# A change to a kernel

A Trainium2 kernel in Tile. Each change is traced through the code before it is run; then its result is given, and at the end why.

## The inputs

From the reference program:

~~~python
D_MODEL = 1024
BATCH = 1
SEQ = 1024
DEPTH = 1
D_MIX = D_MODEL
D_MLSTM = D_MIX // 2
N_MLSTM_HEADS = 4
MLSTM_HEAD_DIM = D_MLSTM // N_MLSTM_HEADS
D_NA = D_MIX - D_MLSTM
N_NA_HEADS = 8
NA_HEAD_DIM = D_NA // N_NA_HEADS
GRID_W = 64
WIN_H_MAX = 8
WIN_W = 16
CHUNK = 128
CONV_W = 3
N_GATE = 4 * N_MLSTM_HEADS
D_FF = 4 * D_MODEL
D_PLE = 256
RMS_EPS = 1e-6
SPLITS = (D_MLSTM, D_MLSTM, D_MLSTM, D_MLSTM, N_GATE, D_NA, D_NA, D_NA)
D_IN_PROJ = sum(SPLITS)
kernel_name = "hybrid_mlstm_natten_block"
_first_inputs = setup_inputs
_narrow_inputs = setup_inputs
~~~

The reference program's inputs, by name, type and shape:

~~~text
x: float32 [1, 1024, 1024]
p: float32 [1, 1, 1024, 256]
norm1_g: float32 [1, 1024]
w_in: float32 [1, 1024, 3600]
conv_w: float32 [1, 3, 1024]
conv_b: float32 [1, 1024]
gate_b: float32 [1, 16]
mlstm_norm_g: float32 [1, 4, 128]
q_norm_g: float32 [1, 8, 64]
k_norm_g: float32 [1, 8, 64]
rpb: float32 [1, 8, 15, 31]
w_out: float32 [1, 1024, 1024]
norm2_g: float32 [1, 1024]
w_ff1: float32 [1, 1024, 4096]
w_ff2: float32 [1, 4096, 1024]
ple_norm_g: float32 [1, 1024]
w_ple_gate: float32 [1, 1024, 1024]
w_ple_up: float32 [1, 256, 1024]
~~~

## The kernel

This version passes the check below. Parts that the changes do not touch are left out, as marked.

~~~python
import numpy as np
import concourse.bacc as _bacc
import concourse.bass as bass
import concourse.tile as tile
from concourse import mybir
from concourse._compat import with_exitstack
from concourse.bass_utils import run_bass_kernel_spmd
F32 = mybir.dt.float32
F32R = mybir.dt.float32r
AF = mybir.ActivationFunctionType
ALU = mybir.AluOpType
PSUM = bass.MemoryType.PSUM
DRAM = bass.MemoryType.DRAM
P = 128
T = 1024
D = 1024
KT = 8
NFILL = 1
NB0 = 3
LAG = 3
FINI = 2
TBJ = (0, 2, 4, 6)
MKEEP = 1
GMC = (0, 2, 3, 4, 5)
FF = 4096
NEG = -1.0e30
EPS = 1e-6
KC0 = (0, 8, 24, 40)
KW = (24, 32, 32, 24)
V_G1, V_G2, V_G3, V_CW, V_CB, V_QG, V_KG = 0, 8, 16, 24, 48, 56, 60
NVEC = 64
C_ID, C_TF, C_TB, C_MF, C_MB, C_BLK, C_CM = 0, 128, 256, 384, 512, 640, 768
NCON = 768 + sum(KW)
@with_exitstack
def tile_block(ctx, tc, xT, pT, w_in, w_out, w_ff1, w_ff2, w_gate, w_up, vecs, gate_b, ng, rpbp, con,
               outT, dbg=None):
    nc = tc.nc
    dbg = dbg or {}
    V, S, G, TE = nc.vector, nc.scalar, nc.gpsimd, nc.tensor
    def dump(name, ap):
        if name in dbg:
            nc.sync.dma_start(dbg[name], ap)
    cp = ctx.enter_context(tc.tile_pool(name="cp", bufs=1))
    big = ctx.enter_context(tc.tile_pool(name="big", bufs=1))
    wp_ctx = tc.tile_pool(name="wp", bufs=2)
    wp = wp_ctx.__enter__()
    dr = ctx.enter_context(tc.tile_pool(name="dr", bufs=1, space=DRAM))
    pmm = ctx.enter_context(tc.tile_pool(name="pmm", bufs=3, space=PSUM))
    def utile(name):
        return big.tile([P, T], F32R, tag="u", bufs=16, name=name)
    def utile32(name):
        return big.tile([P, T], F32, tag="u", bufs=16, name=name)
    def htile(name):
        return big.tile([P, T], F32, tag="h", bufs=8, name=name)
    def mmps(name):
        return pmm.tile([P, 512], F32, tag="mm", name=name)
    vec = cp.tile([P, NVEC], F32, name="vec")
    x_raw = {}
    def vcol(off, j):
        return vec[:, off + j : off + j + 1]
    cn = cp.tile([P, NCON], F32, name="cn")
    ident = cn[:, C_ID : C_ID + P]
    blk = cn[:, C_BLK : C_BLK + P]
    ones = cp.tile([P, P], F32, name="ones")
    V.memset(ones, 1.0)
    epsc = cp.tile([P, 1], F32, name="epsc")
    V.memset(epsc, EPS)
    mhalf = cp.tile([P, 64], F32, name="mhalf")
    V.memset(mhalf, -0.5)
    qgs = cp.tile([P, 4], F32, name="qgs")
    Rb = cp.tile([P, T], F32, name="Rb")
    vd = dr.tile([T, 512], F32, name="vd")
    ogd = dr.tile([T, 512], F32, name="ogd")
    nvd = dr.tile([T, 512], F32, name="nvd")
    qnd = [dr.tile([P, T], F32, name=f"qnd{t}") for t in range(8)]
    upd = [dr.tile([P, T], F32, name=f"upd{e}") for e in range(8)]
    mqd = [dr.tile([P, T], F32, name=f"mqd{t}") for t in range(8)]
    zd = [dr.tile([P, FF // 256, T], F32, name=f"zd{i}") for i in range(3)]
    zd.append(dr.tile([P, FF // 256, 512], F32, name="zd3"))
    Md = dr.tile([P, P], F32, name="Md")
    rnd = [dr.tile([16, P], F32, name=f"rnd{t}") for t in range(8)]
    tabI = [dr.tile([P, 15 * KW[cb]], F32, name=f"tabI{cb}") for cb in range(4)]
    tabU = [dr.tile([P, 15 * KW[cb]], F32, name=f"tabU{cb}") for cb in range(4)]
    last_lo = [None]
    def split(pool, raw, n, tag, name, bufs=None, act_hi=True, lo_eng=None):
        hi = pool.tile([P, n], F32R, tag=tag + "h", name=name + "h", bufs=bufs)
        lo = pool.tile([P, n], F32R, tag=tag + "l", name=name + "l", bufs=bufs)
        if act_hi:
            S.activation(hi, raw, AF.Copy)
        else:
            V.tensor_copy(hi, raw)
        last_lo[0] = (lo_eng or V).tensor_tensor(lo, raw, hi.bitcast(F32), op=ALU.subtract).ins
        return hi, lo
    def load_w(src, kt, n, name, pool=None, tag="w", act_hi=True):
        pool = pool or wp
        raw = pool.tile([P, kt * n], F32, tag=tag + "r", name=name + "r", bufs=3)
        nc.sync.dma_start(raw.rearrange("p (k n) -> p k n", n=n), src)
        hi, lo = split(pool, raw, kt * n, tag, name, act_hi=act_hi)
        v = lambda t: t.rearrange("p (k n) -> p k n", n=n)
        return v(hi), v(lo)
    def wview(w, k0, k1, c0, c1):
        return w[k0 * P : k1 * P, c0:c1].rearrange("(k p) n -> p k n", p=P)
    def passes(ahi, alo, bhi, blo):
        return ((ahi, bhi), (ahi, blo), (alo, bhi))
    def sumsq_to_rstd(acc, cols, name):
        n = len(cols)
        ps = mmps(name + "ps")
        for i in range(n):
            TE.matmul(ps[:, i : i + 1], acc[:, i * P : (i + 1) * P], ones[:, 0:1], start=True, stop=True)
        ms = cp.tile([P, KT], F32, tag="ms", name=name + "ms", bufs=2)
        V.tensor_scalar(ms[:, :n], ps[:, :n], 1.0 / D, EPS, op0=ALU.mult, op1=ALU.add)
        rs = cp.tile([P, KT], F32, tag="rs", name=name + "rs", bufs=2)
        G.tensor_tensor(rs[:, :n], ms[:, :n], mhalf[:, :n], op=ALU.pow)
        return rs
    def bcast_rstd(rs, cols, name, ps_=None):
        for i0 in range(0, len(cols), 4):
            pr = (ps_ or mmps)(f"{name}R{i0}")
            for i in range(i0, i0 + 4):
                TE.matmul(pr[:, (i - i0) * P : (i - i0 + 1) * P], rs[:, i : i + 1].broadcast_to([P, P]), ident,
                          start=True, stop=True)
            S.activation(Rb[:, cols[i0] * P : (cols[i0] + 4) * P], pr, AF.Copy)
    def sw_blocks(j, h1, h2, g1, g2, ta, tb, alloc, B, own):
        def block(nm, src, g):
            hi, lo = alloc(nm, j)
            if g is None:
                S.activation(hi, src, AF.Copy)
                V.tensor_tensor(lo, src, hi.bitcast(F32), op=ALU.subtract)
            else:
                S.activation(hi, src, AF.Copy, scale=g)
                V.scalar_tensor_tensor(lo, src, g, hi.bitcast(F32), op0=ALU.mult, op1=ALU.subtract)
            B[nm, j] = hi, lo
        b11, b12, b21, b22 = h1[:, 0:512], h1[:, 512:], h2[:, 0:512], h2[:, 512:]
        d1, t3, t2, t4 = ta[:, 0:512], ta[:, 512:], tb[:, 0:512], tb[:, 512:]
        if own:
            block("11", b11, g1)
            block("21", b21, g2)
        S.activation(t3, b12, AF.Copy, scale=g1)
        V.scalar_tensor_tensor(t3, b22, g2, t3, op0=ALU.mult, op1=ALU.subtract)
        V.scalar_tensor_tensor(t2, b11, g1, t3, op0=ALU.mult, op1=ALU.add)
        if own:
            block("22", b22, g2)
        block("t2", t2, None)
        G.tensor_tensor(d1, b12, b11, op=ALU.subtract)
        block("t3", t3, None)
        block("t1", d1, g1)
        V.scalar_tensor_tensor(t4, b21, g2, t2, op0=ALU.mult, op1=ALU.subtract)
        block("t4", t4, None)
    def sw_prep(nm, srcs, s1, E_):
        raw = []
        for f in range(2):
            r = wp.tile([P, T], F32, tag="wr", name=f"{nm}_{f}r", bufs=3)
            nc.sync.dma_start(r.rearrange("p (k n) -> p k n", n=P), srcs[f])
            raw.append(r)
        a11, a12, a21, a22 = raw[0][:, 0:512], raw[0][:, 512:], raw[1][:, 0:512], raw[1][:, 512:]
        w = {}
        def put(t_, n, names, x_):
            hi, lo = split(wp, t_, n, "w", f"{nm}_{x_}")
            v = lambda y_: y_.rearrange("p (s k n) -> p s k n", k=4, n=P)
            for i, y_ in enumerate(names):
                w[y_] = v(hi)[:, i], v(lo)[:, i]
        put(raw[0], T, ("11", "12"), "a")
        E_.tensor_tensor(s1, a21, a22, op=ALU.add)
        E_.tensor_tensor(a21, a11, a21, op=ALU.subtract)
        E_.tensor_tensor(a11, s1, a11, op=ALU.subtract)
        E_.tensor_tensor(a12, a12, a11, op=ALU.subtract)
        put(raw[0], T, ("s2", "s4"), "b")
        put(raw[1], T, ("s3", "22"), "c")
        w["ins"] = last_lo[0]
        put(s1, 512, ("s1",), "d")
        return w
    def sw_prods(nm, w, B, z, part, ps_):
        def prod(an, bn):
            ps = ps_(f"{nm}_{an}_{bn}")
            for j in range(4):
                for i, (x_, y_) in enumerate(passes(w[an][0][:, j], w[an][1][:, j], *B[bn, j])):
                    TE.matmul(ps, x_, y_, start=j == 0 and i == 0, stop=j == 3 and i == 2)
            return ps
        add = lambda o, a, b: V.tensor_tensor(o, a, b, op=ALU.add)
        c11, c12, c21, u2 = z[0][:, 0:512], z[0][:, 512:], z[1][:, 0:512], z[1][:, 512:]
        if part == 0:
            S.activation(u2, prod("11", "11"), AF.Copy)
            add(c11, u2, prod("12", "21"))
            add(u2, u2, prod("s2", "t2"))
        else:
            add(c12, u2, prod("s4", "22"))
            add(u2, u2, prod("s3", "t3"))
            add(c21, u2, prod("22", "t4"))
            p5 = prod("s1", "t1")
            add(c12, c12, p5)
            add(u2, u2, p5)
    nps = [0]
    def ps_mix(pool, tag):
        def ps_(name):
            nps[0] += 1
            return mmps(name) if nps[0] % 8 in (5, 6, 7) else pool.tile([P, 512], F32, tag=tag, name=name)
        return ps_
    uhi, ulo = [], []
    gates = cp.tile([P, KT, 16], F32, name="gates")
    gk = {n: cp.tile([P, 64], F32, name=n) for n in ("aa", "MP", "wpv", "wj", "enm")}
    pj_ctx = tc.tile_pool(name="pj", bufs=2)
    pj = pj_ctx.__enter__()
    ngb = pj.tile([P, 512], F32, name="ngb", bufs=1)
    gbb = pj.tile([P, 16], F32, name="gbb", bufs=1)
    m0p_ctx = tc.tile_pool(name="m0p", bufs=5, space=PSUM)
    m0p = m0p_ctx.__enter__()
    def tok_proj(c0, nm, evac, steps=None):
        ws = [load_w(wview(w_in, k, k + 4, c0, c0 + 256), 4, 256, f"{nm}_{k}") for k in (0, 4)]
        return (steps or tok_steps)(ws, nm, evac)
    def tok_steps(ws, nm, evac):
        for j in range(KT):
            js = slice(j * P, (j + 1) * P)
            ps = mmps(f"{nm}p{j}")
            for k in range(KT):
                wh, wl = ws[k // 4]
                for i, (a, b) in enumerate(passes(uhi[k][:, js], ulo[k][:, js], wh[:, k % 4], wl[:, k % 4])):
                    TE.matmul(ps[:, :256], a, b, start=k == 0 and i == 0, stop=k == KT - 1 and i == 2)
            t_ = pj.tile([P, 256], F32, tag="B", name=f"{nm}t{j}", bufs=3)
            evac(t_, ps[:, :256], j)
            yield
    def tok_halves(ws, nm, evac):
        pss = [(mmps(f"{nm}p{j}") if j > 4 else m0p.tile([P, 512], F32, tag="m0", name=f"{nm}p{j}"))[:, :256] for j in range(KT)]
        for k in range(KT):
            wh, wl = ws[k // 4]
            for j in range(KT):
                js = slice(j * P, (j + 1) * P)
                ps = pss[j]
                for i, (a, b) in enumerate(passes(uhi[k][:, js], ulo[k][:, js], wh[:, k % 4], wl[:, k % 4])):
                    TE.matmul(ps, a, b, start=k == 0 and i == 0, stop=k == KT - 1 and i == 2)
                if k == KT - 1:
                    evac(pj.tile([P, 256], F32, tag="B", name=f"{nm}t{j}", bufs=3), ps, j)
            yield
    def proj_o(q, steps=None):
        cs = slice(q * 256, (q + 1) * 256)
        def evac(t_, ps, j):
            S.activation(t_, ps, AF.Sigmoid, scale=rs1[:, j : j + 1])
            V.tensor_tensor(t_, t_, ngb[:, cs], op=ALU.mult)
            nc.sync.dma_start(ogd[j * P : (j + 1) * P, cs], t_)
        return tok_proj(1536 + q * 256, f"o{q}", evac, steps)
    def proj_nv(q):
        def evac(t_, ps, j):
            S.activation(t_, ps, AF.Copy, scale=rs1[:, j : j + 1])
            nc.sync.dma_start(nvd[j * P : (j + 1) * P, q * 256 : (q + 1) * 256], t_)
        return tok_proj(3088 + q * 256, f"nv{q}", evac)
    with tc.tile_pool(name="m0", bufs=2) as m0:
        acc = wp.tile([P, T], F32, tag="wl", name="acc")
        def tm_weights(g, interleave=None):
            n = 256 + 16 * (g == 0)
            hi = m0.tile([P, KT, n], F32R, tag="tmh", name=f"tm{g}h")
            lo = m0.tile([P, KT, n], F32R, tag="tml", name=f"tm{g}l")
            def put(ks, cs, raw):
                S.activation(hi[:, ks, cs], raw, AF.Copy)
                V.tensor_tensor(lo[:, ks, cs], raw, hi[:, ks, cs].bitcast(F32), op=ALU.subtract)
            for k in range(0, KT, 2):
                raw = wp.tile([P, 2, 256], F32, tag="wr", name=f"tm{g}r{k}", bufs=3)
# ... lines 255 to 259 left out
                if k == 0 and g == 0:
                    raw = wp.tile([P, KT, 16], F32, tag="wr", name="tmgr", bufs=3)
# ... lines 262 to 264 left out
        def load_x(k):
            xr = wp.tile([P, T], F32, tag="wh", name=f"xr{k}")
# ... lines 267 to 272 left out
            else:
                sq = wp.tile([P, T], F32, tag="wl", name=f"sq{k}")
                S.activation(sq, xr, AF.Square)
                (V if k % 3 == 0 else G).tensor_tensor(acc, acc, sq, op=ALU.add)
            uhi.append(h)
            ulo.append(l)
        pu = {}
        uph = m0.tile([P, 2, T], F32R, tag="tmh", name="uph")
        upl = m0.tile([P, 2, T], F32R, tag="tml", name="upl")
        for k in range(2):
            prw, urw = (wp.tile([P, T], F32, tag="wr", name=f"{nm}raw{k}", bufs=3) for nm in "pu")
            ph = m0.tile([P, T], F32R, tag="uph", name=f"p{k}h")
            pl = m0.tile([P, T], F32R, tag="upl", name=f"p{k}l")
# ... lines 286 to 295 left out
        for e in range(8):
            up = htile(f"up{e}")
            es = slice(e * P, (e + 1) * P)
            for hf in range(2):
                hs = slice(hf * 512, (hf + 1) * 512)
                ps = m0p.tile([P, 512], F32, tag="m0", name=f"up{e}_{hf}")
                for k in range(2):
                    (wh, wl), (ph, pl) = pu["u", k], pu["p", k]
                    for i, (a, b) in enumerate(passes(wh[:, es], wl[:, es], ph[:, hs], pl[:, hs])):
                        TE.matmul(ps, a, b, start=k == 0 and i == 0, stop=k == 1 and i == 2)
                S.activation(up[:, hs], ps, AF.Copy)
            ups.append(up)
        g0w = tm_weights(0, interleave=load_x)
        for e in range(8):
            nc.gpsimd.dma_start(upd[e], ups[e])
        nc.sync.dma_start(cn, con)
        nc.sync.dma_start(ngb, ng.broadcast_to([P, 512]))
        nc.sync.dma_start(gbb, gate_b.broadcast_to([P, 16]))
        tus = [htile(f"tus{i}") for i in range(2)]
        for t_ in tus:
# ... lines 316 to 318 left out
        def tm_mm(ps, n, k, w, j, first, last):
            js = slice(j * P, (j + 1) * P)
            for i, (a, b) in enumerate(passes(uhi[k][:, js], ulo[k][:, js], w[0][:, k], w[1][:, k])):
                TE.matmul(ps[:, :n], a, b, start=first and i == 0, stop=last and i == 2)
        def tm_evac(g, j, ps):
            r = rs1[:, j : j + 1]
            S.activation(vt[j][:, g * 256 : g * 256 + 256], ps[:, 0:256], AF.Copy, scale=r)
            if g == 0:
                V.scalar_tensor_tensor(gates[:, j, :], ps[:, 256:272], r, gbb, op0=ALU.mult, op1=ALU.add)
            else:
                nc.scalar.dma_start(vd[j * P : (j + 1) * P, :], vt[j])
        def tables(cb):
# ... lines 331 to 334 left out
            for h in range(8):
                src = bass.AP(rpbp.tensor, rpbp.offset + h * 15 * 47 + c_off, [[1, 16], [47, 15], [1, kw]])
                nc.scalar.dma_start(tu[h * 16 : (h + 1) * 16], src)
            V.tensor_tensor(tu, tu, cn[:, None, co : co + kw].broadcast_to([P, 15, kw]), op=ALU.add)
            nc.gpsimd.dma_start(tabU[cb], tu.rearrange("p a b -> p (a b)"))
            V.memset(tu[:, 0:3], NEG)
            V.memset(tu[:, 11:15], NEG)
            nc.gpsimd.dma_start(tabI[cb], tu.rearrange("p a b -> p (a b)"))
        pss = [m0p.tile([P, 512], F32, tag="m0", name=f"tmp0_{j}") for j in range(5)]
        pss += [mmps(f"tmp0_{j}") for j in (5, 6)]
        for k in range(KT):
            for j in range(7):
                tm_mm(pss[j], 272, k, g0w, j, k == 0, k == KT - 1)
        rs1 = sumsq_to_rstd(acc, range(KT), "n1")
        pss.append(mmps("tmp0_7"))
        for k in range(KT):
            tm_mm(pss[7], 272, k, g0w, 7, k == 0, k == KT - 1)
        g1w = tm_weights(1)
        for j in range(8):
            tm_evac(0, j, pss[j])
        bcast_rstd(rs1, range(KT), "n1", lambda n_: m0p.tile([P, 512], F32, tag="m0", name=n_))
        o0 = proj_o(0, tok_halves)
        for j in range(KT):
            ps = m0p.tile([P, 512], F32, tag="m0", name=f"tmp1_{j}")
            for k in range(KT):
                tm_mm(ps, 256, k, g1w, j, k == 0, k == KT - 1)
            tm_evac(1, j, ps)
            if j in TBJ:
                tables(TBJ.index(j))
        dump("rs1", rs1)
        dump("gates", gates)
    def run(it, n=None):
        for i, _ in enumerate(it):
            if n is not None and i == n - 1:
                return
    qk_m, na, B1 = {}, {}, {}
    with tc.tile_pool(name="pq", bufs=1) as pq:
        psq = ps_mix(m0p, "m0")
        def t_alloc(nm, j):
            t_ = pq.tile([P, 2, 512], F32R, tag="b", bufs=16, name=f"u{nm}_{j}")
            return t_[:, 0], t_[:, 1]
        def t_blocks(j):
            xs = []
            for s in range(2):
                k = j + 4 * s
                xs.append(htile(f"x{k}"))
                nc.sync.dma_start(xs[s], xT[k * P : (k + 1) * P, :])
                for h_ in range(2):
                    hs = slice(h_ * 512, (h_ + 1) * 512)
                    B1[f"{s + 1}{h_ + 1}", j] = uhi[k][:, hs], ulo[k][:, hs]
            sw_blocks(j, xs[0], xs[1], vcol(V_G1, j), vcol(V_G1, j + 4), htile(f"ta{j}"), htile(f"tb{j}"), t_alloc, B1, False)
        def qk_prep(c):
            pr, na_ = c // 2, c % 2
            cols = [(2064 if na_ else 0) + 512 * i + pr * P for i in range(2)]
            s1 = pq.tile([P, 512], F32, tag="s1", name=f"s1q_{c}")
            return sw_prep(f"wq{c}", [wview(w_in, 0, 8, c0, c0 + P) for c0 in cols], s1, V if c == 0 else G)
        def finish_m(h, z):
            for isk in range(2):
                t, r = 2 * h + isk, z[isk]
                G.tensor_tensor(r, r, Rb, op=ALU.mult)
                ct = isk * 4 + h
                y = htile(f"mqk{t}")
                S.activation(y, r, AF.Identity, scale=vcol(V_CW, ct * 3 + 1), bias=vcol(V_CB, ct))
                V.scalar_tensor_tensor(y[:, 1:T], r[:, 0 : T - 1], vcol(V_CW, ct * 3), y[:, 1:T], op0=ALU.mult, op1=ALU.add)
                V.scalar_tensor_tensor(y[:, 0 : T - 1], r[:, 1:T], vcol(V_CW, ct * 3 + 2), y[:, 0 : T - 1], op0=ALU.mult, op1=ALU.add)
                S.activation(r, y, AF.Sigmoid)
                if isk:
                    S.activation(y, y, AF.Copy, scale=P ** -0.5)
                G.tensor_tensor(y, y, r, op=ALU.mult)
                if h >= MKEEP:
                    nc.scalar.dma_start(mqd[t], y)
                else:
                    qk_m[t] = y
        def finish_n(pr, z):
            for isk in range(2):
                t, r = 2 * pr + isk, z[isk]
                G.tensor_tensor(r, r, Rb, op=ALU.mult)
                nc.scalar.dma_start(qnd[t], r)
                sq = htile(f"nsq{t}")
                S.activation(sq, r, AF.Square)
                na[t] = sq
        def na_ssq(t):
            sq = na[t]
            pss = mmps(f"ns{t}")
            for c in range(8):
                TE.matmul(pss[:, c:16:8], sq[:, c * P : (c + 1) * P], blk[:, 0:P:64], start=True, stop=True)
            ms = cp.tile([P, 16], F32, tag="nms", name=f"nms{t}", bufs=2)
            V.tensor_scalar(ms, pss[:, 0:16], 1.0 / 64, EPS, op0=ALU.mult, op1=ALU.add)
            G.tensor_tensor(ms, ms, mhalf[:, 0:16], op=ALU.pow)
            na[t] = ms
        def na_store(t):
            pst = mmps(f"nt{t}")
            TE.transpose(pst[:16, 0:P], na[t], ident)
            rT = pj.tile([16, P], F32, tag="nrT", name=f"nrT{t}", bufs=1)
            V.tensor_copy(rT, pst[:16, 0:P])
            nc.sync.dma_start(rnd[t], rT)
        def gate_math():
            sc_ = htile("gsc")
            g5 = gates.rearrange("p c (d t h) -> p d t h c", d=2, t=2)
            lf = sc_[0:P, 0:64].rearrange("p (d h c) -> p d h c", d=2, h=4)
            ab = sc_[0:P, 64:128].rearrange("p (d h c) -> p d h c", d=2, h=4)
            wv_ = sc_[0:P, 128:192].rearrange("p (d h c) -> p d h c", d=2, h=4)
            rc_ = sc_[0:P, 192:256].rearrange("p (d h c) -> p d h c", d=2, h=4)
            for d_ in range(2):
                V.tensor_copy(lf[:, d_], g5[:, d_, 1])
            V.scalar_tensor_tensor(ab, lf, -1.0, lf, op0=ALU.mult, op1=ALU.max)
            S.activation(ab, ab, AF.Exp, scale=-1.0)
            V.tensor_scalar(wv_, ab, 1.0, None, op0=ALU.add)
            V.reciprocal(rc_.rearrange("p d h c -> p (d h c)"), wv_.rearrange("p d h c -> p (d h c)"))
            e2 = sc_[0:P, 256:320].rearrange("p (d h c) -> p d h c", d=2, h=4)
            V.scalar_tensor_tensor(e2, wv_, -1.0, ab, op0=ALU.add, op1=ALU.subtract)
            V.tensor_tensor(e2, e2, rc_, op=ALU.mult)
            S.activation(wv_, wv_, AF.Ln)
            V.tensor_tensor(wv_, wv_, e2, op=ALU.subtract)
            V.scalar_tensor_tensor(lf, lf, 0.0, wv_, op0=ALU.min, op1=ALU.subtract)
            fl = lambda t_: t_.rearrange("p d h c -> p (d h c)")
            lff = fl(lf)
            yield
            gps = mmps("gps")
            TE.matmul(gps[:, 0:32], cn[:, C_TF : C_TF + P], lff[:, 0:32], start=True, stop=True)
            TE.matmul(gps[:, 32:64], cn[:, C_TB : C_TB + P], lff[:, 32:64], start=True, stop=True)
            TE.matmul(gps[:, 64:128], ones, lff, start=True, stop=True)
# ... lines 457 to 482 left out
            MP = gk["MP"]
            V.memset(MP, 0.0)
            for d_ in range(2):
                for h in range(4):
                    o = d_ * 32 + h * 8
                    if d_ == 0:
                        dst, s0, s1 = MP[:, o + 1 : o + 8], maxa[:, o : o + 7], bl[:, o : o + 7]
                    else:
                        dst = MP[:, o : o + 7][:, ::-1]
                        s0 = maxa[:, o + 1 : o + 8][:, ::-1]
                        s1 = bl[:, o + 1 : o + 8][:, ::-1]
                    V.tensor_tensor_scan(dst, s0, s1, 0.0, ALU.max, ALU.add)
            Mx = sc_[0:P, 832:896]
            V.tensor_tensor(Mx, MP, maxa, op=ALU.max)
            MW = sc_[0:P, 896:1024]
            Mt = MW[:, 0:64]
            V.tensor_tensor(Mt, gps3[:, 64:128], MP, op=ALU.max)
            wpv = gk["wpv"]
            V.tensor_tensor(wpv, MP, Mx, op=ALU.subtract)
            S.activation(wpv, wpv, AF.Exp)
            wj = gk["wj"]
            V.tensor_tensor(wj, aa, Mx, op=ALU.subtract)
            S.activation(wj, wj, AF.Exp)
            enm = gk["enm"]
            V.tensor_tensor(enm, bcum, Mt, op=ALU.add)
            S.activation(enm, enm, AF.Exp, scale=-1.0)
            V.tensor_tensor(MW[:, 64:128], MP, Mt, op=ALU.subtract)
            S.activation(MW[:, 64:128], MW[:, 64:128], AF.Exp)
            yield
            gps4 = mmps("gps4")
            TE.transpose(gps4[:, 0:P], MW, ident)
            MT_ = pj.tile([P, P], F32, name="MT_", bufs=1)
            V.tensor_copy(MT_, gps4[:, 0:P])
            nc.sync.dma_start(Md, MT_)
            dump("aa", aa)
            dump("Mt", Mt)
            dump("MP", MP)
            dump("bcum", bcum)
        run(o0, 4)
        w = qk_prep(0)
        run(o0)
        for j in range(4):
            t_blocks(j)
        gm = gate_math()
        zs = {}
        def finish_qk(c):
            if c % 2:
                finish_n(c // 2, zs.pop(c))
            else:
                finish_m(c // 2, zs.pop(c))
        for c in range(8):
            z = zs[c] = htile(f"zq{c}"), htile(f"zk{c}")
            sw_prods(f"q{c}", w, B1, z, 0, psq)
            if c:
                with tc.issue_after(w["ins"]):
                    finish_qk(c - 1)
            if c in GMC:
                next(gm, None)
            if c > 2 and c % 2:
                na_ssq(c - 3)
            sw_prods(f"q{c}", w, B1, z, 1, psq)
            if c > 2 and c % 2:
                na_ssq(c - 2)
            if c > 3 and c % 2 == 0:
                na_store(c - 4)
                na_store(c - 3)
            if c + 1 < 8:
                w = qk_prep(c + 1)
        finish_qk(7)
    m0p_ctx.__exit__(None, None, None)
    y_m = []
    aa, MP, wpv, wj, enm = (gk[n] for n in ("aa", "MP", "wpv", "wj", "enm"))
    m1p_ctx = tc.tile_pool(name="m1p", bufs=1, space=PSUM)
    m1p = m1p_ctx.__enter__()
    with tc.tile_pool(name="m1", bufs=2) as m1:
        heads = {}
        def mlstm_front(h):
            for t in (2 * h, 2 * h + 1):
                if t not in qk_m:
                    qk_m[t] = htile(f"mq{t}")
                    nc.sync.dma_start(qk_m[t], mqd[t])
            q, k = qk_m[2 * h], qk_m[2 * h + 1]
            y = htile(f"y{h}")
            G.memset(y[:, 0:1], 0.0)
            cs = lambda c: slice(c * P, (c + 1) * P)
            vh = m1.tile([P, 8, 130], F32, tag="vh", name=f"vh{h}")
            nc.sync.dma_start(vh[:, :, 0:P], vd[:, cs(h)].rearrange("(c p) e -> p c e", p=P))
            G.memset(vh[:, :, P:130], 1.0)
            Es, qw = [], []
            for d_ in range(2):
                o = d_ * 32 + h * 8
                row = lambda r_: Md[r_ : r_ + 8, :].rearrange("c l -> (c l)")[None, :].broadcast_to([P, T])
                mb = m1.tile([P, 8, P], F32, tag="mb", name=f"mb{h}_{d_}", bufs=3)
                mbf = mb.rearrange("p c l -> p (c l)")
                nc.sync.dma_start(mbf, row(o))
                w = m1.tile([P, 8, P], F32, tag="qw", name=f"qw{h}_{d_}", bufs=3)
                wf = w.rearrange("p c l -> p (c l)")
                nc.sync.dma_start(wf, row(64 + o))
                msk = cn[:, C_MB : C_MB + P] if d_ else cn[:, C_MF : C_MF + P]
                G.tensor_tensor(mb, mb, msk[:, None, :].broadcast_to([P, 8, P]), op=ALU.add)
                for c in range(8):
                    S.activation(mb[:, c], mb[:, c], AF.Exp, scale=-1.0, bias=aa[:, o + c : o + c + 1])
                V.tensor_tensor(wf, wf, q, op=ALU.mult)
                Es.append(mb)
                qw.append(w)
            heads[h] = y, vh, Es, qw, q, k
        def mlstm_front2(h):
            y, vh, Es, qw, q, k = heads[h]
            cs = lambda c: slice(c * P, (c + 1) * P)
            kt = m1.tile([P, 8, P], F32, tag="kt", name=f"kt{h}", bufs=1)
            for g in range(2):
                pt = m1p.tile([P, 4, P], F32, tag="t", name=f"pt{h}_{g}")
                for c in range(4):
                    TE.transpose(pt[:, c], k[:, cs(4 * g + c)], ident)
                S.activation(kt[:, 4 * g : 4 * g + 4], pt, AF.Copy)
                pS = m1p.tile([P, 4, P], F32, tag="s", name=f"pS{h}_{g}")
                for c in range(4):
                    TE.matmul(pS[:, c], k[:, cs(4 * g + c)], q[:, cs(4 * g + c)], start=True, stop=True)
                for d_ in range(2):
                    e = Es[d_][:, 4 * g : 4 * g + 4]
                    V.tensor_tensor(e, pS, e, op=ALU.mult)
            heads[h] = y, vh, Es, qw, kt
        def mlstm_sweeps(h):
            y, vh, Es, qw, kt = heads.pop(h)
            hh = m1.tile([P, 8, P], F32, tag="hh", name=f"hh{h}", bufs=2)
            ms = m1.tile([P, 8], F32, tag="hms", name=f"hms{h}")
            st = [None, None]
            seen = set()
            for i in range(8):
                if i == FINI and h:
                    with tc.issue_after(pe_last.ins), tc.issue_after(dve_last.ins):
                        mlstm_finish(h - 1)
                for d_ in range(2):
                    o = d_ * 32 + h * 8
                    c = 7 - i if d_ else i
                    C = st[d_]
                    col = slice(o + c, o + c + 1)
                    num = m1p.tile([P, 129], F32, tag="num", name=f"num{h}_{d_}_{c}", bufs=2)
                    if i:
                        TE.matmul(num, qw[d_][:, c], C, start=True, stop=False)
                    pe_last = TE.matmul(num, Es[d_][:, c], vh[:, c, 0:129], start=i == 0, stop=True)
                    if i < 7:
                        wv = m1.tile([P, 129], F32, tag="wv", name=f"wv{h}_{d_}_{c}", bufs=3)
                        G.tensor_scalar(wv, vh[:, c, 0:129], wj[:, col], 1.0, op0=ALU.mult, op1=ALU.mult)
                        kv = m1p.tile([P, 129], F32, tag="kv", name=f"kv{h}_{d_}_{c}", bufs=1)
                        TE.matmul(kv, kt[:, c], wv, start=True, stop=True)
                        Cn = m1.tile([P, 129], F32, tag="C", name=f"C{h}_{d_}_{c}", bufs=4)
                        if i:
                            V.scalar_tensor_tensor(Cn, C, wpv[:, col], kv, op0=ALU.mult, op1=ALU.add)
                        else:
                            V.tensor_copy(Cn, kv)
                        st[d_] = Cn
                    den = m1.tile([P, 2], F32, tag="den", name=f"den{h}_{d_}_{c}", bufs=4)
                    V.tensor_tensor(den[:, 0:1], num[:, P : P + 1], enm[:, col], op=ALU.max)
                    V.scalar_tensor_tensor(den[:, 0:1], num[:, P : P + 1], -1.0, den[:, 0:1], op0=ALU.mult, op1=ALU.max)
                    dve_last = V.reciprocal(den[:, 1:2], den[:, 0:1])
                    if c not in seen:
                        seen.add(c)
                        S.activation(hh[:, c], num[:, 0:P], AF.Copy, scale=den[:, 1:2])
                    else:
                        V.scalar_tensor_tensor(hh[:, c], num[:, 0:P], den[:, 1:2], hh[:, c], op0=ALU.mult, op1=ALU.add)
                        sq = m1.tile([P, P], F32, tag="hsq", name=f"hsq{h}_{c}", bufs=2)
                        S.activation(sq, hh[:, c], AF.Square, accum_out=ms[:, c : c + 1])
            V.tensor_scalar(ms, ms, 1.0 / P, EPS, op0=ALU.mult, op1=ALU.add)
            rs = m1.tile([P, 8], F32, tag="hrs", name=f"hrs{h}")
            G.tensor_tensor(rs, ms, mhalf[:, 0:8], op=ALU.pow)
            heads[-1 - h] = y, rs, hh
        def mlstm_finish(h):
            y, rs, hh = heads.pop(-1 - h)
            ogs = m1.tile([P, 8, P], F32, tag="ogs", name=f"ogs{h}", bufs=1)
            nc.sync.dma_start(ogs, ogd[:, h * P : (h + 1) * P].rearrange("(c p) e -> p c e", p=P))
            for g in range(2):
                pt = m1p.tile([P, 4, P], F32, tag="t", name=f"py{h}_{g}")
                for c in range(4 * g, 4 * g + 4):
                    V.scalar_tensor_tensor(hh[:, c], hh[:, c], rs[:, c : c + 1], ogs[:, c], op0=ALU.mult, op1=ALU.mult)
                    TE.transpose(pt[:, c - 4 * g], hh[:, c], ident)
                S.activation(y[:, g * 512 : (g + 1) * 512], pt.rearrange("p c l -> p (c l)"), AF.Copy)
            y_m.append(y)
            dump(f"y{h}", y)
        mlstm_front(0)
        nv0 = proj_nv(0)
        run(nv0)
        na_store(4)
        na_store(5)
        na_ssq(6)
        mlstm_front2(0)
        o1 = proj_o(1)
        for h in range(4):
            mlstm_sweeps(h)
            if h < 3:
                run(o1, 3)
                mlstm_front(h + 1)
                mlstm_front2(h + 1)
            if h == 0:
                na_ssq(7)
            if h == 1:
                na_store(6)
                na_store(7)
        mlstm_finish(3)
    m1p_ctx.__exit__(None, None, None)
    if dbg.get("stop") == "m1":
        return
    yhi, ylo = [], []
    with tc.tile_pool(name="m2", bufs=2) as m2, tc.tile_pool(name="m2p", bufs=2, space=PSUM) as m2p:
        for h in range(4):
            a, b = utile(f"yh{h}"), utile(f"yl{h}")
            S.activation(a, y_m[h], AF.Copy)
            V.tensor_tensor(b, y_m[h], a.bitcast(F32), op=ALU.subtract)
            yhi.append(a)
            ylo.append(b)
        nv3 = nvd.rearrange("(r c) e -> r c e", c=64)
        def load_vw(pr):
            vw = m2.tile([P, 4, 4, P], F32, tag="vw", name=f"vw{pr}")
            for cb in range(4):
                kw = KW[cb]
                for rc in range(4):
                    nc.sync.dma_start(vw[0 : 4 * kw, rc, cb, :],
                                      nv3[rc * 4 : rc * 4 + 4, KC0[cb] : KC0[cb] + kw, pr * P : (pr + 1) * P])
            return vw
        def unit_order(t_, rb):
            v = t_.rearrange("p (b r c i) -> p b c r i", b=2, r=8, c=4)[:, rb]
            return v[:, :, ::-1, ::-1]
        nv1 = proj_nv(1)
        hres = []
        pv_last = [None]
        TQ = (nc.sync, nc.gpsimd)
        def natten_pair(pr):
            vw = load_vw(pr)
            qr = m2.tile([P, T], F32, tag="nraw", name=f"qr{pr}")
            kr = m2.tile([P, T], F32, tag="nraw", name=f"kr{pr}")
            for t, raw in ((2 * pr, qr), (2 * pr + 1, kr)):
                nc.sync.dma_start(raw, qnd[t])
                rb_ = m2.tile([P, T], F32, tag="nrn", name=f"nrb{t}", bufs=1)
                nc.sync.dma_start(rb_, rnd[t].rearrange("(h c) l -> h (c l)", h=2)[:, None, :].broadcast_to([2, 64, T]))
                gcol = vcol(V_KG, pr) if t % 2 else qgs[:, pr : pr + 1]
                V.scalar_tensor_tensor(raw, raw, gcol, rb_, op0=ALU.mult, op1=ALU.mult)
            kh = m2.tile([P, T], F32R, tag="kh", name=f"kh{pr}", bufs=1)
            kl = m2.tile([P, T], F32R, tag="kl", name=f"kl{pr}", bufs=1)
            qh = m2.tile([P, 8, P], F32R, tag="qh", name=f"qh{pr}", bufs=1)
            ql = m2.tile([P, 8, P], F32R, tag="ql", name=f"ql{pr}", bufs=1)
            S.activation(kh, kr, AF.Copy)
            V.tensor_tensor(kl, kr, kh.bitcast(F32), op=ALU.subtract)
            uo = lambda t_, rb: t_[:, rb * 4 : rb * 4 + 4].rearrange("p c (r i) -> p c r i", i=16)
            for rb in range(2):
                V.tensor_copy(uo(qh, rb), unit_order(qr, rb))
                V.tensor_tensor(uo(ql, rb), unit_order(qr, rb), uo(qh, rb).bitcast(F32), op=ALU.subtract)
            ya, yb = utile(f"yh{4 + pr}"), utile(f"yl{4 + pr}")
            g3 = lambda t_: t_.rearrange("p (r c) -> p r c", c=64)
            for rb in range(2):
                pv = m2p.tile([P, 4, P], F32, tag="pv", name=f"pv{pr}_{rb}", bufs=1)
                for cb in range(4):
# ... lines 734 to 736 left out
                    tab = m2.tile([P, 2, 384], F32, tag="tab", name=f"tab{pr}_{u}", bufs=3)
                    io, bo = (0, 64) if rb == 0 else (64, 0)
                    r_0, a0, dead = (4, 0, 8) if rb == 0 else (0, 4, 0)
                    for tb, p0, r0, c0, nr in ((tabI[cb], io, 0, 0, 12), (tabU[cb], bo, r_0, a0, 8)):
                        for s in range(2):
                            src = bass.AP(tb.tensor, tb.offset + (2 * pr + s) * 16 * 15 * kw + r0 * kw,
                                          [[kw, 4], [15 * kw, 16], [1, nr * kw]])
                            TQ[s].dma_start(tab[p0 : p0 + 64, s, c0 * kw : (c0 + nr) * kw], src)
                    G.memset(tab[bo : bo + 64, :, dead * kw : (dead + 4) * kw], NEG)
                    pts = []
                    for s in range(2):
                        hp = slice(64 * s, 64 * s + 64)
                        sc = m2p.tile([P, 12, kw], F32, tag="sc", name=f"sc{pr}_{u}_{s}")
# ... lines 750 to 753 left out
                        st = m2.tile([P, 4], F32, tag="st", name=f"st{pr}_{u}_{s}", bufs=4)
# ... lines 755 to 759 left out
                        pt = m2p.tile([P, 3, P], F32, tag="pt", name=f"pt{pr}_{u}_{s}")
                        for j in range(3):
                            TE.transpose(pt[: 4 * kw, j], pb[:, j * 4 * kw : (j + 1) * 4 * kw], ident)
                        pT = m2.tile([P, 3, P], F32, tag="pT", name=f"pT{pr}_{u}_{s}", bufs=2)
                        if s:
                            V.tensor_copy(pT[: 4 * kw], pt[: 4 * kw])
                        else:
                            S.activation(pT[: 4 * kw], pt[: 4 * kw], AF.Copy)
                        pts.append(pT)
                    for j in range(3):
                        for s in range(2):
# ... lines 771 to 775 left out
                V.tensor_tensor(unit_order(yb, rb), pv4, unit_order(ya, rb).bitcast(F32), op=ALU.subtract)
            yhi.append(ya)
            ylo.append(yb)
            dump(f"yb{pr}", ya.bitcast(F32))
        def out_proj(k0, k1):
            nk = k1 - k0
            for e0 in range(0, 8, 2):
                wh, wl = load_w(wview(w_out, k0, k1, e0 * P, (e0 + 2) * P), nk, 2 * P, f"wo{k0}_{e0}")
                for e in (e0, e0 + 1):
                    hres.append(htile(f"h{e}"))
                    nc.sync.dma_start(hres[e], xT[e * P : (e + 1) * P, :])
                    ec = slice((e - e0) * P, (e - e0 + 1) * P)
                    for half in range(2):
                        out_part(e, half, k0, wh[:, :, ec], wl[:, :, ec], mmps)
        def out_part(e, half, k0, wh, wl, ps_):
            nk = wh.shape[1]
            hs = slice(half * 512, (half + 1) * 512)
            ps = ps_(f"op{k0}_{e}_{half}")
            for k in range(nk):
                for i, (a, b) in enumerate(passes(wh[:, k], wl[:, k], yhi[k0 + k][:, hs], ylo[k0 + k][:, hs])):
                    TE.matmul(ps, a, b, start=k == 0 and i == 0, stop=k == nk - 1 and i == 2)
            V.tensor_tensor(hres[e][:, hs], hres[e][:, hs], ps, op=ALU.add)
        def out_w(j, k0, k1):
            nk = k1 - k0
            raw = wp.tile([P, 2, nk, P], F32, tag="wr", name=f"wo{k0}_{j}r", bufs=3)
            for s in range(2):
                e = j + 4 * s
                nc.sync.dma_start(raw[:, s], wview(w_out, k0, k1, e * P, (e + 1) * P))
            wh, wl = split(wp, raw.rearrange("p s k n -> p (s k n)"), 2 * nk * P, "w", f"wo{k0}_{j}")
            v = lambda t_: t_.rearrange("p (s k n) -> p s k n", s=2, n=P)
            return v(wh), v(wl)
        def out_pair(j, k0, w, ps_):
            for s in range(2):
                for half in range(2):
                    out_part(j + 4 * s, half, k0, w[0][:, s], w[1][:, s], ps_)
        natten_pair(0)
        run(nv1)
        natten_pair(1)
        natten_pair(2)
# ... lines 815 to 819 left out
    NC_ = FF // 256
    NB = 17
    ffp_ctx = tc.tile_pool(name="ffp", bufs=5, space=PSUM)
    ffp = ffp_ctx.__enter__()
    ps_ = ps_mix(ffp, "ff")
    with tc.tile_pool(name="ff1", bufs=1) as ff1:
        B = {}
        acc2 = utile32("acc2")
        def sq_acc(acc, src, name):
            sq = utile32(name)
            S.activation(sq, src, AF.Square)
            G.tensor_tensor(acc, acc, sq, op=ALU.add)
        def b_alloc(nm, j):
            if len(B) < NB:
                t_ = ff1.tile([P, 2, 512], F32R, tag="b", bufs=NB, name=f"b{nm}_{j}")
            else:
                t_ = utile(f"b{nm}_{j}").rearrange("p (a b) -> p a b", a=2)
            return t_[:, 0], t_[:, 1]
        def blocks(j):
            h1, h2 = hres[j], hres[j + 4]
            sw_blocks(j, h1, h2, vcol(V_G2, j), vcol(V_G2, j + 4), utile32(f"ta{j}_"), utile32(f"tb{j}_"), b_alloc, B, True)
            for i, t_ in enumerate((h1, h2)):
                if j == 0 and i == 0:
                    S.activation(acc2, t_, AF.Square)
                else:
                    sq_acc(acc2, t_, f"sq2_{j}_{i}")
        def prep(c):
            s1 = ff1.tile([P, 512], F32, tag="s1", name=f"s1_{c}")
            return sw_prep(f"w1_{c}", [wview(w_ff1, 0, 8, (2 * c + f) * P, (2 * c + f + 1) * P) for f in range(2)],
                           s1, V if c == 0 else G)
        def ff2_early(c):
            return zsplit(utile32(f"zr2_{c}"), utile(f"zh2_{c}"), utile(f"zl2_{c}"), zd[2][:, c]), w2_blocks(2, c)
        zt = {}
        sk, dv = {}, []
        def w2raw(i, c, rows, e0, e1, pool, tag, bufs):
            raw = pool.tile([P, T], F32, tag=tag, name=f"w2r{i}_{c}", bufs=bufs)
            n = e1 - e0
            for s, f in enumerate(rows):
                nc.sync.dma_start(raw[:, s * n : (s + 1) * n], w_ff2[f * P : (f + 1) * P, e0:e1])
            return raw
        def w2_blocks(i, c):
            wr = wp, "wr", 3
            if i == 0:
# ... lines 863 to 871 left out
                hl = wp.tile([P, T], F32R, tag="wh", name=f"w2h0_{c}"), wp.tile([P, T], F32R, tag="wl", name=f"w2l0_{c}")
# ... lines 873 to 877 left out
            if i == 1:
                src = sk.pop(c)
            elif i == 2:
                src = w2raw(i, c, (2 * c + 1, 2 * c), 0, 512, *wr)
# ... lines 882 to 884 left out
        def zsplit(raw, hi, lo, src):
            nc.sync.dma_start(raw, src)
            S.activation(hi, raw, AF.Copy)
            dv.append(V.tensor_tensor(lo, raw, hi.bitcast(F32), op=ALU.subtract).ins)
            return hi, lo
        def products(c, w, part):
            if part == 0:
                zt[c] = utile32(f"z{c}_0"), utile32(f"z{c}_1")
            sw_prods(f"p{c}", w, B, zt[c], part, ps_)
        def finish(c):
            z = zt.pop(c)
            for z_ in z:
                V.scalar_tensor_tensor(z_, z_, 0.0, Rb, op0=ALU.max, op1=ALU.mult)
                S.activation(z_, z_, AF.Square)
            b11, b12, b21, b22 = z[0][:, 0:512], z[0][:, 512:], z[1][:, 0:512], z[1][:, 512:]
            tz = utile32(f"tz{c}")
            t3, t2 = tz[:, 0:512], tz[:, 512:]
            def put(i, s, src):
                nc.scalar.dma_start(zd[i][:, c, s * 512 : (s + 1) * 512], src)
# ... lines 904 to 924 left out
        for c in range(NC_):
# ... lines 926 to 928 left out
            if c == 1:
                bcast_rstd(rs2, range(KT), "n2")
                finish(0)
            products(c, w, 1)
            if c == 0:
                rs2 = sumsq_to_rstd(acc2, range(KT), "n2")
            if c + 1 < NC_:
                w = prep(c + 1)
# ... lines 937 to 940 left out
    with tc.tile_pool(name="ff2", bufs=2) as ff2:
        acc3, hg3 = {}, {}
        ADD = {"P1": ((0, 0), (0, 1), (1, 0), (1, 1)), "P2": ((0, 0),), "P3": ((0, 1),), "P4": ((1, 0),),
               "P5": ((0, 1), (1, 1)), "P6": ((0, 1), (1, 0), (1, 1)), "P7": ((1, 0), (1, 1))}
        def zload(i, c):
            t_ = [ff2.tile([P, T], dt, tag=x_, name=f"{x_}{i}_{c}") for x_, dt in (("zr", F32), ("zh", F32R), ("zl", F32R))]
            return zsplit(*t_, zd[i][:, 2 * c : 2 * c + 2].rearrange("p c t -> p (c t)") if i == 3 else zd[i][:, c])
        def step(i, c):
            with tc.issue_after(dv[-LAG]):
                return zload(i, c), w2_blocks(i, c)
        ev = []
        def ff2_sweep(i, nxt, names, ops, between, nadd):
            ps = {(n, e): ps_(f"f2_{n}_{e}") for n in names for e in range(4)}
            nst = NC_ // 2 if i == 3 else NC_
            for c in range(nst):
                (zh, zl), (wh, wl) = ops[c] if c < len(ops) else step(i, c)
                for s in range(2):
                    ss = slice(s * 512, (s + 1) * 512)
                    n = names[s % len(names)]
                    st, sp = c == 0 and (s == 0 or len(names) == 2), c == nst - 1 and (s == 1 or len(names) == 2)
                    for e in range(4):
                        es = slice(s * 512 + e * P, s * 512 + (e + 1) * P)
                        for k, (a, b) in enumerate(passes(wh[:, es], wl[:, es], zh[:, ss], zl[:, ss])):
                            pe_last = TE.matmul(ps[n, e], a, b, start=st and k == 0, stop=sp and k == 2)
                for _ in range(min(nadd, len(ev))):
                    add_h(*ev.pop(0))
                for f_, *a_ in between.get(c, ()):
                    f_(*a_)
            ops = [step(nxt, 0)] if nxt is not None else None
            for k, n in enumerate(names):
                for e in range(4):
                    src = ps[n, e]
                    if len(ADD[n]) > 1:
                        src = ff2.tile([P, 512], F32, tag=("gp", "up", "sq", "acc")[e], name=f"ev{n}_{e}")
# ... lines 975 to 980 left out
        def add_h(t, r, e, src):
            o = hres[4 * r + e][:, t * 512 : (t + 1) * 512]
            V.tensor_tensor(o, o, src, op=ALU.add)
        def norm_half(hf, e0=0, e1=8):
            hs = slice(hf * 512, (hf + 1) * 512)
            if e0 == 0:
                acc3[hf] = ff2.tile([P, 512], F32, tag="acc", name=f"acc3_{hf}")
            for e in range(e0, e1):
# ... lines 989 to 995 left out
                else:
                    sq = ff2.tile([P, 512], F32, tag="sq", name=f"sq3_{hf}_{e}")
# ... lines 998 to 1000 left out
        def gate_w(e):
            src, nm = wview(w_gate, 0, 8, e * P, (e + 1) * P), f"wg{e}"
            raw = wp.tile([P, T], F32, tag="wr", name=nm + "r", bufs=3)
            nc.sync.dma_start(raw.rearrange("p (k n) -> p k n", n=P), src)
            hl = split(wp, raw, T, "w", nm) if e < 2 else split(ff2, raw, T, "z", nm) if e < 4 else split(ff2, raw, T, "g", nm, bufs=4)
            gw[e] = [t_.rearrange("p (k n) -> p k n", n=P) for t_ in hl]
        def gate_mm(e, hf):
            ps = ps_(f"g{hf}_{e}")
            for k in range(KT):
                b = hg3[hf, k]
                for i, (x_, y_) in enumerate(passes(gw[e][0][:, k], gw[e][1][:, k], b[:, 0], b[:, 1])):
                    TE.matmul(ps, x_, y_, start=k == 0 and i == 0, stop=k == KT - 1 and i == 2)
            return ps
        def gate_evac(e, hf, ps):
            hs = slice(hf * 512, (hf + 1) * 512)
            up = ff2.tile([P, 512], F32, tag="up", name=f"up{hf}_{e}")
            nc.sync.dma_start(up, upd[e][:, hs])
            t_ = ff2.tile([P, 512], F32, tag="gp", name=f"gp{hf}_{e}")
            V.tensor_tensor(t_, ps, Rb[:, hs], op=ALU.mult)
            S.activation(t_, t_, AF.Sigmoid)
            V.tensor_tensor(t_, t_, up, op=ALU.mult)
            V.tensor_tensor(hres[e][:, hs], hres[e][:, hs], t_, op=ALU.add)
            nc.sync.dma_start(outT[e * P : (e + 1) * P, hs], hres[e][:, hs])
        GE = (4, 5, 6, 7, 2, 3, 0, 1)
# ... lines 1025 to 1070 left out
def _pack(x, p, norm1_g, w_in, conv_w, conv_b, gate_b, mlstm_norm_g, q_norm_g, k_norm_g, rpb,
# ... lines 1072 to 1078 left out
    C = np.ascontiguousarray
# ... lines 1080 to 1086 left out
def kernel(**inputs):
    arrays = _pack(**inputs)
    nc = _bacc.Bacc("TRN2", target_bir_lowering=False, num_devices=1)
    aps = [
        nc.dram_tensor(n, v.shape, mybir.dt.from_np(v.dtype), kind="ExternalInput").ap()
        for n, v in arrays.items()
    ]
    outT = nc.dram_tensor("outT", (D, T), F32, kind="ExternalOutput").ap()
    with tile.TileContext(nc) as tc:
        tile_block(tc, *aps, outT)
    r = run_bass_kernel_spmd(nc, [arrays], core_ids=[0])
    return np.ascontiguousarray(r.results[0]["outT"].T)[None]
~~~

## The check

Each version is built for the chip and then run in the instruction-level simulator with its race detector on. The run must end, and the outputs must be finite and agree with the reference within bounds. A version can fail by a data race, a semaphore race, a deadlock, NaN or inf, wrong values, a read of memory that it has not written, or a refusal by the build. The simulator fills memory that was never written with NaN and refuses most reads of bytes that still belong to an earlier tile. Tile gives a tile its slot at its first write; tiles of one tag take their slots in the order in which the code first writes them, while other ready work may be reordered; a deadlock over slots is found when the kernel is built.

## Change 1, to the kernel above

~~~diff
--- before.py
+++ after.py
@@ -20,7 +20,8 @@
 LAG = 3
 FINI = 2
 TBJ = (0, 2, 4, 6)
-MKEEP = 1
+MKEEP = 0
+ORD = ('m0', 'n0', 'm1', 'n1', 'm2', 'm3', 'n2', 'n3')
 GMC = (0, 2, 3, 4, 5)
 FF = 4096
 NEG = -1.0e30
@@ -384,14 +385,14 @@
                     B1[f"{s + 1}{h_ + 1}", j] = uhi[k][:, hs], ulo[k][:, hs]
             sw_blocks(j, xs[0], xs[1], vcol(V_G1, j), vcol(V_G1, j + 4), htile(f"ta{j}"), htile(f"tb{j}"), t_alloc, B1, False)
         def qk_prep(c):
-            pr, na_ = c // 2, c % 2
+            pr, na_ = int(ORD[c][1]), ORD[c][0] == "n"
             cols = [(2064 if na_ else 0) + 512 * i + pr * P for i in range(2)]
             s1 = pq.tile([P, 512], F32, tag="s1", name=f"s1q_{c}")
             return sw_prep(f"wq{c}", [wview(w_in, 0, 8, c0, c0 + P) for c0 in cols], s1, V if c == 0 else G)
-        def finish_m(h, z):
+        def finish_m(h, z, E_):
             for isk in range(2):
                 t, r = 2 * h + isk, z[isk]
-                G.tensor_tensor(r, r, Rb, op=ALU.mult)
+                E_.tensor_tensor(r, r, Rb, op=ALU.mult)
                 ct = isk * 4 + h
                 y = htile(f"mqk{t}")
                 S.activation(y, r, AF.Identity, scale=vcol(V_CW, ct * 3 + 1), bias=vcol(V_CB, ct))
@@ -405,10 +406,10 @@
                     nc.scalar.dma_start(mqd[t], y)
                 else:
                     qk_m[t] = y
-        def finish_n(pr, z):
+        def finish_n(pr, z, E_):
             for isk in range(2):
                 t, r = 2 * pr + isk, z[isk]
-                G.tensor_tensor(r, r, Rb, op=ALU.mult)
+                E_.tensor_tensor(r, r, Rb, op=ALU.mult)
                 nc.scalar.dma_start(qnd[t], r)
                 sq = htile(f"nsq{t}")
                 S.activation(sq, r, AF.Square)
@@ -526,10 +527,8 @@
         gm = gate_math()
         zs = {}
         def finish_qk(c):
-            if c % 2:
-                finish_n(c // 2, zs.pop(c))
-            else:
-                finish_m(c // 2, zs.pop(c))
+            (finish_m if ORD[c][0] == "m" else finish_n)(int(ORD[c][1]), zs.pop(c), G if c < 7 else V)
+        todo = []
         for c in range(8):
             z = zs[c] = htile(f"zq{c}"), htile(f"zk{c}")
             sw_prods(f"q{c}", w, B1, z, 0, psq)
@@ -538,14 +537,17 @@
                     finish_qk(c - 1)
             if c in GMC:
                 next(gm, None)
-            if c > 2 and c % 2:
-                na_ssq(c - 3)
+            if c > 1 and ORD[c - 2][0] == "n":
+                t = 2 * int(ORD[c - 2][1])
+                na_ssq(t)
+                todo.append(t)
             sw_prods(f"q{c}", w, B1, z, 1, psq)
-            if c > 2 and c % 2:
-                na_ssq(c - 2)
-            if c > 3 and c % 2 == 0:
-                na_store(c - 4)
-                na_store(c - 3)
+            if c > 1 and ORD[c - 2][0] == "n":
+                na_ssq(t + 1)
+                todo.append(t + 1)
+            elif todo:
+                na_store(todo.pop(0))
+                na_store(todo.pop(0))
             if c + 1 < 8:
                 w = qk_prep(c + 1)
         finish_qk(7)
@@ -579,7 +581,7 @@
                 wf = w.rearrange("p c l -> p (c l)")
                 nc.sync.dma_start(wf, row(64 + o))
                 msk = cn[:, C_MB : C_MB + P] if d_ else cn[:, C_MF : C_MF + P]
-                G.tensor_tensor(mb, mb, msk[:, None, :].broadcast_to([P, 8, P]), op=ALU.add)
+                (G if h else V).tensor_tensor(mb, mb, msk[:, None, :].broadcast_to([P, 8, P]), op=ALU.add)
                 for c in range(8):
                     S.activation(mb[:, c], mb[:, c], AF.Exp, scale=-1.0, bias=aa[:, o + c : o + c + 1])
                 V.tensor_tensor(wf, wf, q, op=ALU.mult)
@@ -662,9 +664,6 @@
         mlstm_front(0)
         nv0 = proj_nv(0)
         run(nv0)
-        na_store(4)
-        na_store(5)
-        na_ssq(6)
         mlstm_front2(0)
         o1 = proj_o(1)
         for h in range(4):
@@ -674,6 +673,9 @@
                 mlstm_front(h + 1)
                 mlstm_front2(h + 1)
             if h == 0:
+                for t in todo:
+                    na_store(t)
+                na_ssq(6)
                 na_ssq(7)
             if h == 1:
                 na_store(6)
~~~

### Trace

1. The diff in order.
 - `MKEEP` goes from 1 to 0, so the tiles of head 0 also go through `mqd[0]`, `mqd[1]`. `ORD` is new.
 - `qk_prep` takes pair and kind from `ORD[c]`, which moves the `w_in` columns.
 - `finish_m` and `finish_n` take an engine `E_` for the multiply by `Rb` (SBUF, tag "h").
 - `finish_qk` dispatches on `ORD[c]`, with V at c = 7. A list `todo` appears.
 - The loop's `na_ssq`/`na_store` calls are keyed on `ORD[c - 2]` and `todo`. They touch tags "mm", "nms", "nrT", the "h" tiles `nsq{t}`, and DRAM `rnd[t]`.
 - `mlstm_front` adds the mask on V for h = 0 and on G otherwise.
 - `na_store(4)`, `na_store(5)`, `na_ssq(6)` after `run(nv0)` are removed.
 - At h == 0 there is now a loop over `todo`, then `na_ssq(6)` and `na_ssq(7)`.

2. `ORD` and the weight columns. Index by index: 0 m0, 1 n0, 2 m1, 3 n1, 4 m2, 5 m3, 6 n2, 7 n3. Each of m0..m3 and n0..n3 occurs once. For c = 5, `pr` = 3 and `na_` is False, so cols = 384 and 896. For c = 6, `pr` = 2 and cols = 2320 and 2832. The old form gave the same columns for m3 and n2, only in other trips. `finish_qk(c)` reads the same `ORD[c]`, so product and finish agree. Nothing is mislabelled here.

3. Does `MKEEP = 0` leave `mlstm_front(0)` without its operands? `if h >= MKEEP` is true for h = 0, so `nc.scalar.dma_start(mqd[t], y)` writes `mqd[0]` and `mqd[1]`. `qk_m` stays empty, and `if t not in qk_m:` makes `htile(f"mq{t}")` and loads `mqd[t]` on the sync queue. The Trainium skill's DMA page says that two DMAs are ordered only by waiting on the first one's completion semaphore. Both touch a tracked DRAM tile, and Tile places that wait. The operands arrive.

4. Engine legality. With `E_` = V, `r` and `Rb` are both SBUF tiles of 128 partitions starting at 0, so the two inputs share a start quadrant. The in-place multiply has equal element positions on input and output. The mask add on V has `mb` and `cn`, also from partition 0. No PSUM operand reaches G through these lines.

5. Slots of tag "h", 8 in all. At c = 3: `gsc`, `nsq0`, `nsq1`, `zq2`, `zk2`, `zq3`, `zk3` make 7, and `mqk2` makes 8. `mqk3` waits for the release of `zq2` or of `mqk2` after its store, and neither needs `mqk3`. At c = 5 the same shape recurs with `nsq2`, `nsq3`, z4 and z5. Before the change `mqk0` and `mqk1` stayed live as well, two more. After the loop `nsq6` and `nsq7` stay until the h == 0 trip. With `mq0`, `mq1`, `y0` that is 5; after `mlstm_front2(0)` releases the first pair, `y0`, `mq2`, `mq3`, `y1`, `nsq6`, `nsq7` is 6. No slot cycle shows.

6. Does every t get an `na_ssq` and an `na_store`? The new loop run by hand:
 - c = 0, 1: `c > 1` is false and `todo` is empty, so nothing.
 - c = 2: `ORD[0]` is m0, `todo` empty, nothing.
 - c = 3: `ORD[1]` is n0. t = 0: `na_ssq(0)`, then `na_ssq(1)`; `todo` = [0, 1]. `finish_n(0)` ran at c = 2, so `na[0]` and `na[1]` exist.
 - c = 4: `ORD[2]` is m1; stores 0 and 1; `todo` = [].
 - c = 5: `ORD[3]` is n1; `na_ssq(2)`, `na_ssq(3)`; `todo` = [2, 3].
 - c = 6: `ORD[4]` is m2; stores 2 and 3; `todo` = [].
 - c = 7: `ORD[5]` is m3; `todo` is empty, so nothing.
 The n2 entry sits at index 6 and would need c = 8, which `range(8)` never reaches. `na_ssq(4)` and `na_ssq(5)` are not called in the loop.

7. Are they called later? At h == 0 the code is `for t in todo: na_store(t)`, and `todo` is [] there, so no store is issued. Then `na_ssq(6)` and `na_ssq(7)` follow, and at h == 1 `na_store(6)` and `na_store(7)`. The block that held `na_store(4)` and `na_store(5)` is deleted. The only line that writes `rnd` is `nc.sync.dma_start(rnd[t], rT)` in `na_store`. Hence `rnd[4]` and `rnd[5]` have no writer. `finish_n(2)` at c = 7 does write `na[4]` and `na[5]`, but only as `nsq` tiles that nobody reads.

8. Who reads `rnd[4]`? `natten_pair(2)` is called in a printed line. It runs t over 4 and 5 with `nc.sync.dma_start(rb_, rnd[t].rearrange(...)...)`, then multiplies: `V.scalar_tensor_tensor(raw, raw, gcol, rb_, ...)`. Each `rnd[t]` is its own DRAM tile `dr.tile([16, P], F32, name=f"rnd{t}")`, so no other tile's store could fill it. The source of that DMA is a tile never written. `natten_pair` has left-out lines, but the load and the multiply are printed.

9. Remaining places. `rnd[6]` and `rnd[7]`: `finish_qk(7)` sets `na[6]`, `na[7]`; ssq at h == 0, store at h == 1, before the `m2` pool; sound. `nrT` has bufs=1, and each store is followed by its own DMA before reuse, with the wait generated. `nms` has bufs=2: ssq 6 and 7 are written at h == 0 and read at h == 1 with nothing between, so two slots suffice. `gate_math` still gets five `next` calls from `GMC`; its left-out lines are untouched.

10. Weighing. The change makes `todo` look self-balancing, yet n2 at index 6 falls off the end of a loop that lags by two. The missing writes of `rnd[4]` and `rnd[5]` hold on every schedule, and no earlier deadlock or race was found. The load in `natten_pair(2)` should be met first as a read of never-written memory. If the DMA were let through, its NaN fill would reach pair 2's q and k, so NaN is the second candidate. The forecast is a failure on the unwritten read.

Verdict before the run: it reads memory that it has not written, or goes out of bounds (chance of passing: 2 in 100).

### Result

The version produced NaN or inf.

~~~text
NonfiniteError: rnd4_115 has 131072 nan elements, 100%
~~~

## Trying a fix

Steps 6 to 8 found this: n2 at index 6 gets no `na_ssq` or `na_store`, so `rnd[4]` has no writer. The message's rnd4 is that tile, and 131072 = 2 x 64 x 1024 is its broadcast load into `rb_`; `rnd[5]` has the same gap. Pair 2 must enter `todo`.

~~~diff
--- before.py
+++ after.py
@@ -665,4 +665,7 @@
         nv0 = proj_nv(0)
         run(nv0)
+        for t in (4, 5):
+            na_ssq(t)
+            todo.append(t)
         mlstm_front2(0)
         o1 = proj_o(1)
~~~

The existing loop at h == 0 now stores 4 and 5, so both `rnd` tiles are written before `natten_pair(2)`. The two "nms" slots hold 4 and 5 until those stores, and only then do `na_ssq(6)` and `na_ssq(7)` need them. Tag "h" holds `nsq4` to `nsq7`, `mq0`, `mq1` and `y0`, 7 of 8 slots, before the new calls release two. A hidden fault in left-out lines is the main risk. Chance of passing: 91 in 100.

The patched version passed the check.

The pass confirms that the missing calls for pair 2 were the fault, and that tags "h" and "nms" have room for them; it was not run on a chip. The patch cures the fault, keeps the order in `ORD` and the rest of the change, and adds only the waits of the new calls and of the stores that they feed, for whose "nms" slots `na_ssq(6)` and `na_ssq(7)` now wait. Trip c = 7 is another place for the two `na_ssq` calls; no run tested it.

## Why change 1 failed

The deciding rules are the code's own dataflow, in which `natten_pair(2)` needs a writer for both of its `rnd` tiles, and the checker's NaN fill. Before the change, c = 7 ran `na_ssq(4)` and `na_ssq(5)`, and both stores followed `run(nv0)`. By the code a chip would be harmed: pair 2's q and k would be scaled by whatever DRAM held (not run).

The trace in hindsight. The cause was right: steps 6 and 7 decided it by running the `todo` loop to c = 7, and step 8 found the reader. Step 10 is false in how the fault would show: "met first as a read of never-written memory". The run ended in a nonfinite report instead, which step 10 ranked only second. Since a deadlock over slots is found when the kernel is built and this version reached the simulator, the result also bears out step 5's finding of no slot cycle on tag "h". The failing run could not clear the rest of the change; the patched version's pass does, for the check. Step 7's "The only line that writes `rnd`" could be read only in the printed lines, and the message bears it out for `rnd[4]`; step 9 assumes that the hidden part of `gate_math` is unaffected.

To carry over. When a reordering feeds a loop that handles entry `c - 2` at trip c, run it to the last trip and list, for each DRAM tile read later, the call that writes it, above all where the old tail calls are deleted.
